# A change to a kernel

A Trainium2 kernel in raw Bass. Each change is traced through the code before it is run; then its result is given, and at the end why.

## The inputs

From the reference program:

~~~python
D_MODEL = 1024
BATCH = 1
SEQ = 1024
DEPTH = 2
N_META = 16
CHUNK = 64
META_PAD = CHUNK - N_META
D_MIX = D_MODEL
LRU_WIDTH = D_MIX // 2
LRU_HEADS = 8
LRU_HEAD_DIM = LRU_WIDTH // LRU_HEADS
LRU_C = 8.0
CONV_WIDTH = 4
CONV_LEFT = 2
CONV_RIGHT = CONV_WIDTH - 1 - CONV_LEFT
GLA_WIDTH = D_MIX - LRU_WIDTH
GLA_HEADS = 4
GLA_DV = GLA_WIDTH // GLA_HEADS
GLA_DK = GLA_DV // 2
GLA_RANK = 16
GLA_GATE_NORM = 16.0
D_FF = 4 * D_MODEL
EPS = 1e-6
IN_WIDTHS = [LRU_WIDTH, LRU_WIDTH,
             GLA_HEADS * GLA_DK, GLA_HEADS * GLA_DK,
             GLA_WIDTH, GLA_WIDTH,
             GLA_RANK, GLA_RANK]
D_IN = int(sum(IN_WIDTHS))
IN_SPLITS = [int(s) for s in np.cumsum(IN_WIDTHS)[:-1]]
kernel_name = "bidir_hymba_rglru_gla_block"
_drawn_inputs = setup_inputs
def setup_inputs(seed: int = 0) -> dict:
    key = jax.random.key(seed)
    ks = iter(jax.random.split(key, 40))
    nrm = lambda shape, scale: jax.random.normal(next(ks), shape, jnp.float32) * scale
    gain = lambda shape: 1.0 + nrm(shape, 0.05)
    def lam(shape):
        u = jax.random.uniform(next(ks), shape, jnp.float32, 0.9, 0.999)
        s = u ** (1.0 / LRU_C)
        return jnp.log(s) - jnp.log1p(-s)
    L = DEPTH
    return {
        "x": nrm((BATCH, SEQ, D_MODEL), 1.0),
        "meta_tokens": nrm((N_META, D_MODEL), 1.0),
        "norm_mix_pre": gain((L, D_MODEL)),
        "norm_mix_post": gain((L, D_MODEL)),
        "norm_mlp_pre": gain((L, D_MODEL)),
        "norm_mlp_post": gain((L, D_MODEL)),
        "w_in": nrm((L, D_MODEL, D_IN), D_MODEL ** -0.5),
        "conv_w": nrm((L, CONV_WIDTH, LRU_WIDTH), CONV_WIDTH ** -0.5),
        "conv_b": nrm((L, LRU_WIDTH), 0.01),
        "lru_wa_f": nrm((L, LRU_HEADS, LRU_HEAD_DIM, LRU_HEAD_DIM), LRU_HEAD_DIM ** -0.5),
        "lru_ba_f": nrm((L, LRU_WIDTH), 0.01),
        "lru_wx_f": nrm((L, LRU_HEADS, LRU_HEAD_DIM, LRU_HEAD_DIM), LRU_HEAD_DIM ** -0.5),
        "lru_bx_f": nrm((L, LRU_WIDTH), 0.01),
        "lru_lambda_f": lam((L, LRU_WIDTH)),
        "lru_wa_b": nrm((L, LRU_HEADS, LRU_HEAD_DIM, LRU_HEAD_DIM), LRU_HEAD_DIM ** -0.5),
        "lru_ba_b": nrm((L, LRU_WIDTH), 0.01),
        "lru_wx_b": nrm((L, LRU_HEADS, LRU_HEAD_DIM, LRU_HEAD_DIM), LRU_HEAD_DIM ** -0.5),
        "lru_bx_b": nrm((L, LRU_WIDTH), 0.01),
        "lru_lambda_b": lam((L, LRU_WIDTH)),
        "gla_wg_f": nrm((L, GLA_RANK, GLA_HEADS * GLA_DK), GLA_RANK ** -0.5),
        "gla_bg_f": nrm((L, GLA_HEADS * GLA_DK), 0.1),
        "gla_wg_b": nrm((L, GLA_RANK, GLA_HEADS * GLA_DK), GLA_RANK ** -0.5),
        "gla_bg_b": nrm((L, GLA_HEADS * GLA_DK), 0.1),
        "gla_head_norm": gain((L, GLA_WIDTH)),
        "w_out": nrm((L, D_MIX, D_MODEL), D_MIX ** -0.5),
        "w_mlp_up": nrm((L, D_MODEL, D_FF), D_MODEL ** -0.5),
        "w_mlp_down": nrm((L, D_FF, D_MODEL), D_FF ** -0.5),
    }
def setup_inputs(seed=0):
    import zlib
    import numpy as np
    out = dict(_drawn_inputs(seed))
    spreads = {}
    factors = {'lru_ba_f': 51.006,
     'lru_bx_f': 34.426,
     'lru_ba_b': 47.313,
     'lru_bx_b': 31.446,
     'gla_bg_f': 3.101,
     'gla_bg_b': 3.131}
    for name, (base, spread) in spreads.items():
        noise = np.random.default_rng([zlib.crc32(name.encode()), seed]).standard_normal(out[name].shape)
        drawn = base * np.exp(spread * noise) if base else spread * noise
        out[name] = __import__('jax').numpy.asarray(drawn.astype(out[name].dtype))
    for name, factor in factors.items():
        out[name] = (out[name] * factor).astype(out[name].dtype)
    return out
~~~

## The kernel

This version passes the check below. Parts that the changes do not touch are left out, as marked.

~~~python
import concourse.bass as bass
from concourse import mybir
from contextlib import ExitStack
from dataclasses import dataclass
L = 2
D = 1024
N_META, SEQ = 16, 1024
NT = N_META + SEQ
NB, BN = 3, 348
NP = NB * BN
KT = D // 128
LW, LT = 512, 4
# ... lines 13 to 15 left out
F_TILES, GROUPS, GT = 32, 8, 4
# ... lines 17 to 19 left out
U_OUT, U_MLP = 20, 28
UNITS = U_MLP + 8 * GROUPS
PAIRS = UNITS // 2
# ... lines 23 to 38 left out
PRODUCTS = 7
# ... lines 40 to 45 left out
PARTS = 2 * PRODUCTS
# ... lines 47 to 60 left out
ROW_PARTS = ((0, 4), (6, 4), (4, 2))
# ... lines 62 to 110 left out
def units_before_last(l): return U_MLP + 8 * (GROUPS - 1) - 4 * counted_last(l)
# ... lines 112 to 117 left out
def trunk_kernel(nc, x_in, w_units, w_zg, w_gates, w_decay, params, h_out):
# ... lines 119 to 122 left out
    with ctx:
# ... lines 124 to 128 left out
        w_raw = sb("w_raw", [128, 2, 8, 128])
# ... lines 130 to 191 left out
        wslots = (w_hl[:, 0], w_hl[:, 1], w_third, w_fourth, *w_out)
# ... lines 193 to 196 left out
        raws = (w_raw[:, 0], w_raw[:, 1], *(r[:, :, :] for r in r_extra))
# ... lines 198 to 221 left out
        w_rounded = sem("w_rounded")
        w_ready = sem("w_ready")
# ... lines 224 to 274 left out
        def _(sp):
            sp.sem_inc(w_ready, 2)
# ... lines 277 to 284 left out
            def pair(l, i, count=None):
                for s in range(2):
                    sp.wait_ge(w_ready, (l * PAIRS + (i if count is None else count)) * 2 + s + 1)
                    sp.dma_start(w_raw[:, s], w_units[l, i * 2 + s]).then_inc(w_loaded[s], 16)
            def middle_group(l, g):
                first, count = U_MLP + 8 * g, U_MLP // 2 + 4 + 2 * (g - 1)
                pair(l, U_MLP // 2 + 4 * g + 1, count + 1)
# ... lines 292 to 294 left out
                for s in range(2):
                    sp.wait_ge(w_ready, (l * PAIRS + count + 2) * 2 + s + 1)
# ... lines 297 to 299 left out
                for s, part in ((0, W_S2), (1, W_S3)):
                    sp.wait_ge(wpart_ready, PRODUCTS * (g - 1) + part + 1)
                    sp.dma_start(w_raw[:, s], w_units[l, first + 8 + s]).then_inc(w_loaded[s], 16)
            for l in range(L):
# ... lines 304 to 306 left out
                        load_x(n)
                else:
                    sp.wait_ge(mm_done, FIRST + done(l - 1, J_SG[0]))
                sp.dma_start(zg_raw[:, :, :], w_zg[l]).then_inc(zgw_loaded, 16)
                sp.dma_start(gates_raw[:, :, :], w_gates[l, 0]).then_inc(gatew_loaded, 16)
                sp.dma_start(decay_w[:, :], w_decay[l].rearrange("h r n -> (h r) n")).then_inc(decayw_loaded, 16)
                pair(l, 1)
                for t in range(1, LT):
                    sp.wait_ge(gates_ready, l * LT + t)
                    sp.dma_start(gates_raw[:, :, :], w_gates[l, t]).then_inc(gatew_loaded, 16)
                    pair(l, t + 1)
                if l < SEVEN:
                    with sp.Fori(LT + 1, PAIRS) as i:
                        pair(l, i)
                else:
                    with sp.Fori(LT + 1, U_MLP // 2 + 5) as i:
                        pair(l, i)
                    with sp.Fori(1, GROUPS - 1) as g:
                        middle_group(l, g)
                    for i in range(PAIRS - 3, PAIRS):
                        pair(l, i, i - 2 * MIDDLE)
        @block.gpsimd
        def _(pool):
            nc.gpsimd.memset(ones[:, :], 1.0).then_inc(const_step, 1)
            nc.gpsimd.memset(ident[:, :], 0.0).then_inc(const_step, 1)
            nc.gpsimd.memset(reset[:, :], 1.0).then_inc(const_step, 1)
            nc.gpsimd.memset(eps[:, :], EPS).then_inc(const_step, 1)
            pool.wait_ge(const_step, 4)
            nc.gpsimd.memset(reset[:, 0:NT + 1:C], 0.0).then_inc(const_step, 1)
            nc.gpsimd.affine_select(out=ident[:, :], in_=ident[:, :], compare_op=ALU.not_equal, fill=1.0,
                                    base=0, pattern=[[-1, 128]], channel_multiplier=1).then_inc(const_step, 1)
            nc.gpsimd.memset(T[0][0:C, 0:C], 1.0).then_inc(const_step, 1)
            pool.wait_ge(const_step, 7)
            nc.gpsimd.affine_select(out=T[0][0:C, 0:C], in_=T[0][0:C, 0:C], compare_op=ALU.is_gt, fill=0.0,
                                    base=0, pattern=[[-1, C]], channel_multiplier=1).then_inc(const_step, 1)
            pool.wait_ge(const_step, 8)
            nc.gpsimd.tensor_copy(later[:, :, :], T[0][0:C, 0:C].unsqueeze(1).to_broadcast([C, HEADS, C]))\
                .then_inc(const_ready, 1)
            pool.wait_ge(par_loaded, 16)
            def split(l, i, s, before, slot):
                unit = (l * PAIRS + i) * 2 + s
                pool.wait_ge(w_loaded[s], 16 * (l * PAIRS + i + 1))
                pool.wait_ge(mm_done, FIRST + before)
                pool.sem_inc(waited_pool, 1)
                nc.gpsimd.tensor_scalar(slot[:, 0], w_raw[:, s], 1.0, 1.0, ALU.mult, ALU.mult).then_inc(w_rounded, 1)
                pool.wait_ge(w_rounded, unit + 1)
                nc.gpsimd.tensor_tensor(slot[:, 1], w_raw[:, s], slot[:, 0].bitcast(f32), ALU.subtract).then_inc(w_ready, 1)
            def split_pair(l, i, before0, before1, slots=(0, 1)):
                for s, before in ((0, before0), (1, before1)):
                    split(l, i, s, before, wslots[slots[s]])
            def ups(l, g):
                i0 = U_MLP // 2 + 4 * g
                split_pair(l, i0, done(l, j_down(g - 1, 5)), done(l, j_down(g - 1, 7)))
                split_pair(l, i0 + 1, done(l, j_up(g, 0)), done(l, j_up(g, 1)))
            def downs(l, g, before0, before1):
                i0 = U_MLP // 2 + 4 * g
                split_pair(l, i0 + 2, before0, before1)
                split_pair(l, i0 + 3, done(l, j_down(g, 1)), done(l, j_down(g, 3)))
            def rounded(l, g, part, before):
                raw = (0, 2, 3, 2, 0, 1, 3)[part]
                if part == W_A11:
                    pool.wait_ge(quarter_loaded[0], 16 * g)
                elif part == W_A12:
                    pool.wait_ge(quarter_loaded[3], 32 * g - 16)
                elif part == W_A22:
                    pool.wait_ge(quarter_loaded[3], 32 * g)
                else:
                    pool.wait_ge(wsum_made, 4 * (g - 1) + {W_S1: SUM_S1, W_S2: SUM_S2, W_S3: SUM_S3, W_S4: SUM_S4}[part] + 1)
                before()
                pool.sem_inc(waited_pool, 1)
                nc.gpsimd.tensor_scalar(wslots[W_SLOT[part]][:, 0], raws[raw], 1.0, 1.0, ALU.mult, ALU.mult).then_inc(wpart_hi, 1)
            def middle_group(l, g):
                def products(n):
                    return lambda: pool.wait_ge(part_done, (PARTS - 1) * (g - 1) + 2 * n)
                def jobs(j):
                    return lambda: pool.wait_ge(mm_done, FIRST + done(l, j))
                def up(i, before):
                    count = U_MLP // 2 + 4 + 2 * (g - 1) + i // 2
                    s = i % 2
                    pool.wait_ge(w_loaded[s], 16 * (l * PAIRS + count + 1))
# ... lines 387 to 394 stand in the diff
                rounded(l, g, W_S1, jobs(j_up(g, 2)))
                rounded(l, g, W_A12, jobs(j_up(g, 3)))
                rounded(l, g, W_S4, products(1))
                rounded(l, g, W_S2, products(2))
                rounded(l, g, W_S3, products(3))
                rounded(l, g, W_A22, products(4))
                up(4, products(5))
                up(5, products(6))
            def split_gates(l, t):
                pool.wait_ge(gatew_loaded, 16 * (l * LT + t + 1))
                pool.wait_ge(mm_done, FIRST + (done(l, j_lru(t - 1, 3)) if t > 0 else l * NJ))
                pool.sem_inc(waited_pool, 1)
                nc.gpsimd.tensor_scalar(gates_hl[:, 0], gates_raw[:, :, :], 1.0, 1.0, ALU.mult, ALU.mult).then_inc(gates_hi, 1)
                pool.wait_ge(gates_hi, l * LT + t + 1)
                nc.gpsimd.tensor_tensor(gates_hl[:, 1], gates_raw[:, :, :], gates_hl[:, 0].bitcast(f32), ALU.subtract)\
                    .then_inc(gates_ready, 1)
            for l in range(L):
                if l > 0:
                    split(l, 0, 0, done(l - 1, j_down(GROUPS - 1, 1)), wslots[0])
                    pool.wait_ge(acc_done, total(adds, l - 1, 1) + whole_adds(l - 1, 1) + LATE[l - 1][1])
                    split(l, 0, 1, done(l - 1, j_down(GROUPS - 1, 3)), wslots[1])
                else:
                    for s in range(2):
                        pool.wait_ge(w_loaded[s], 16)
                        nc.gpsimd.tensor_scalar(wslots[s][:, 0], w_raw[:, s], 1.0, 1.0, ALU.mult, ALU.mult).then_inc(w_rounded, 1)
                pool.wait_ge(zgw_loaded, 16 * (l + 1))
                pool.sem_inc(waited_pool, 1)
                nc.gpsimd.tensor_scalar(zg_hl[:, :, 0], zg_raw[:, :, :], 1.0, 1.0, ALU.mult, ALU.mult).then_inc(zgw_step, 1)
                pool.wait_ge(zgw_step, l + 1)
                nc.gpsimd.tensor_tensor(zg_hl[:, :, 1], zg_raw[:, :, :], zg_hl[:, :, 0].bitcast(f32), ALU.subtract)\
                    .then_inc(zgw_ready, 1)
                split(l, 1, 0, done(l, j_gate(0)), wslots[1])
                split_gates(l, 0)
                split(l, 1, 1, done(l, j_x(0)), wslots[0])
                split(l, 2, 0, done(l, j_v(0)), wslots[1])
                split_gates(l, 1)
                split(l, 2, 1, done(l, j_x(1)), wslots[0])
                split(l, 3, 0, done(l, j_gate(1)), wslots[1])
                split(l, 3, 1, done(l, j_v(1)), wslots[0])
                split_gates(l, 2)
                split(l, 4, 0, done(l, j_x(2)), wslots[1])
                split(l, 4, 1, done(l, j_gate(2)), wslots[0])
                split(l, 5, 0, done(l, j_v(2)), wslots[1])
                split_gates(l, 3)
                split(l, 5, 1, done(l, j_x(3)), wslots[0])
                split_pair(l, 6, done(l, j_gate(3)), done(l, j_v(3)), (1, 0))
                split_pair(l, 7, done(l, J_Q[0]), done(l, J_Q[1]), (1, 0))
                split_pair(l, 8, done(l, J_K[0]), done(l, J_K[1]), (1, 0))
                split_pair(l, 9, done(l, J_SG[0]), done(l, J_SG[1]), (1, 0))
                split_pair(l, U_OUT // 2, done(l, J_SG[2]), done(l, J_SG[3]), (1, 0))
                pool.wait_ge(x_lo, l * X_PER + NX + LT)
                split_pair(l, U_OUT // 2 + 1, done(l, J_SG[3]), done(l, J_SG[3]), (4, 5))
                split_pair(l, U_OUT // 2 + 2, done(l, J_O + 1), done(l, J_O))
                split_pair(l, U_OUT // 2 + 3, done(l, J_O + 1), done(l, J_O + 1), (2, 3))
                split_pair(l, U_MLP // 2, done(l, J_O + 2), done(l, J_O + 3), (4, 5))
                split(l, U_MLP // 2 + 1, 0, done(l, J_O + 4), wslots[0])
                pool.wait_ge(x_lo, l * X_PER + NX + LT + HEADS + behind_mixer(l).pieces)
                split(l, U_MLP // 2 + 1, 1, done(l, J_O + 5), wslots[1])
                downs(l, 0, done(l, j_up(0, 2)), done(l, j_up(0, 3)))
                g = GROUPS - 1
                if l < SEVEN:
                    with pool.Fori(1, GROUPS - 1) as g:
                        ups(l, g)
                        downs(l, g, done(l, j_up(g, 2)), done(l, j_up(g, 3)))
                    g = GROUPS - 1
                    ups(l, g)
                else:
                    split_pair(l, U_MLP // 2 + 4, done(l, j_down(0, 5)), done(l, j_down(0, 7)))
# ... lines 463 to 468 stand in the diff
                    split_pair(l, U_MLP // 2 + 4 * g + 3, done(l, J_O + 6), done(l, J_O + 7), (2, 3))
                else:
                    split(l, units_before_last(l) // 2 + 2, 0, done(l, j_down(g - 1, 7)), wslots[2])
                    pool.wait_ge(y_summed, 8)
                    split(l, units_before_last(l) // 2 + 2, 1, done(l, J_O + 7), wslots[3])
                    split_pair(l, units_before_last(l) // 2 + 3, done(l, j_up(g, 2)), done(l, j_up(g, 3)))
        @block.tensor
        def _(pe):
            def product(out, w, xs, first, last, t=FULL):
                for n, (wp, xp) in enumerate(((w[0], xs[0]), (w[0], xs[1]), (w[1], xs[0]))):
                    for b in range(t.nb):
                        ins = nc.tensor.matmul(out[:, b, 0:t.width(b)], wp, xp[:, t.used(b)],
                                               start=first and n == 0, stop=last and n == 2)
                return ins
            def wslot(s, k):
                return wslots[s][:, 0, k, :], wslots[s][:, 1, k, :]
            def xtile(k):
                return X[:, k, 0, :], X[:, k, 1, :]
            def take_set(l, j):
                pe.wait_ge(ps_free[j % 2], FIRST + l * SET_JOBS[j % 2] + j // 2)
            def unit_job(l, unit, s, jp, jx, out=None):
                pe.wait_ge(w_ready, l * UNITS + unit + 3)
                pe.wait_ge(ps_free[jp % 2], FIRST + l * SET_JOBS[jp % 2] + jx)
                t = behind_mixer(l)
                for k in range(KT):
                    ins = product(ps(jp, t=t) if out is None else out, wslot(s, k), xtile(k), k == 0, k == KT - 1, t)
                ins.then_inc(mm_done, 1)
            def take_sum_bank(l, norm, b):
                pe.wait_ge(sum_read, sum_index(l, norm, b) + 1)
            def add_piece(l, norm, n, sbase):
                t, b, first, last = of_norm(l, norm), n // QT, n % QT == 0, n % QT == QT - 1
                if first:
                    take_sum_bank(l, norm, b)
                if sbase == 0:
                    pe.wait_ge(sq_added, n + 1)
                    nc.tensor.matmul(sum_bank(l, norm, b), ones[:, :], sq(t, n)[:, 0, :], start=first, stop=last)\
                        .then_inc(sum_done if last else sq_read, 1)
                    return
                pe.wait_ge(sq_h, sbase + n + 1)
                nc.tensor.matmul(sum_bank(l, norm, b), ones[:, :], sq(t, n)[:, 0, :], start=first, stop=False)
                nc.tensor.matmul(sum_bank(l, norm, b), ones[:, :], sq(t, n)[:, 1, :], start=False, stop=last)\
                    .then_inc(sum_done if last else sq_read, 1)
            def first_pair(l, norm, unit, j, slots, xbase, sbase, last_sum):
                t = of_norm(l, norm)
                def hi_passes(u, b, k, parts=(0, 1)):
                    w = wslot(slots[u], k)
                    for n in parts:
                        nc.tensor.matmul(ps(j + u, t=t)[:, b, 0:t.width(b)], w[n], xtile(k)[0][:, t.used(b)], start=k == 0 and n == 0, stop=False)
                def lo_pass(u, b, k):
                    return nc.tensor.matmul(ps(j + u, t=t)[:, b, 0:t.width(b)], wslot(slots[u], k)[0], xtile(k)[1][:, t.used(b)],
                                            start=False, stop=k == KT - 1)
                for n in range(t.pieces):
                    m, b = piece(n)
                    late = b == t.nb - 1
                    lag = [k - QT for k in (m, m + 1) if k >= QT] if late else [m, m + 1]
                    at_start = n == 0 and sbase == 0
                    if at_start:
                        take_set(l, j)
                        take_set(l, j + 1)
                        for u in range(2):
                            pe.wait_ge(w_rounded, u + 1)
                            pe.wait_ge(x_hi, xbase + n + 1)
                            for k in (m, m + 1):
                                hi_passes(u, b, k, (0,))
                        for u in range(2):
                            pe.wait_ge(w_ready, u + 3)
                            for k in (m, m + 1):
                                hi_passes(u, b, k, (1,))
                    else:
                        if n == 0:
                            pe.wait_ge(w_ready, l * UNITS + unit + 3)
                            take_set(l, j)
                        pe.wait_ge(x_hi, xbase + n + 1)
                        for k in (m, m + 1):
                            hi_passes(0, b, k)
                        if n == 0:
                            pe.wait_ge(w_ready, l * UNITS + unit + 1 + 3)
                            take_set(l, j + 1)
                        for k in lag:
                            hi_passes(1, b, k)
# ... lines 549 to 563 left out
            def by_blocks(l, phase, units, slots, xs, sums):
                t, late, j0, first_block = projected_tokens(l, phase), LATE[l][phase], j_late(l, phase), total(blocks, l, phase)
                per_unit, last_k = late // len(units), len(xs) - 1
                def job(b, u, ks):
                    q = b * late + u
                    if ks[0] == 0:
# ... lines 570 to 577 left out
                        if b == 0 and u % per_unit == 0:
                            pe.wait_ge(w_ready, l * UNITS + units[u // per_unit] + 3)
# ... lines 580 to 620 left out
            def down_unit(l, g, i):
                s, t = i % 2, behind_mixer(l)
                pe.wait_ge(w_ready, l * UNITS + U_MLP + 8 * g + 4 + i + 3)
# ... lines 624 to 636 left out
            def middle_group(l, g):
                for i in range(GT):
                    count = U_MLP + 8 + 4 * (g - 1) + i
                    unit_job(l, count, i % 2, J_MLP + i, (J_MLP + i) // 2 + 6 * g, up_banks(i))
                for part in range(PRODUCTS):
# ... lines 642 to 645 left out
                    for h in range(2):
# ... lines 647 to 660 left out
                        if n < PARTS - 1:
# ... lines 662 to 666 left out
            def to_rows(l, h, part):
# ... lines 668 to 672 left out
                first, count = ROW_PARTS[part]
                for i in range(count):
                    ins = nc.tensor.transpose(banks[0:C, 6 + n % 2, i * DV:(i + 1) * DV], vT[:, h, chunk(first + i)], ident[:, :])
                ins.then_inc(g_vt, 1)
            def unit_with(l, unit, j, hooks):
                pe.wait_ge(w_ready, l * UNITS + unit + 3)
# ... lines 679 to 685 left out
            def gla(l, xbase):
# ... lines 687 to 757 left out
                def gate_part(h, k):
                    if k == 0:
                        pe.wait_ge(w_ready, l * UNITS + U_SG + h + 3)
# ... lines 761 to 775 left out
                for c in range(NC):
# ... lines 777 to 782 left out
                    elif c == 7:
                        pe.wait_ge(w_ready, l * UNITS + U_OUT + 3)
# ... lines 785 to 792 left out
                pe.wait_ge(w_ready, l * UNITS + U_OUT + 1 + 3)
# ... lines 794 to 803 left out
            for l in range(L):
# ... lines 805 to 834 left out
                first_pair(l, PRE_MLP, U_MLP, J_MLP, (4, 5), xbase + NX + LT + HEADS, l * 2 * NX + NX, (l, 0, behind_mixer(l).nb - 1))
                unit_job(l, U_MLP + 2, 0, J_MLP + 2, (J_MLP + 2) // 2)
                unit_job(l, U_MLP + 3, 1, J_MLP + 3, (J_MLP + 3) // 2)
                for i in range(4):
                    down_unit(l, 0, i)
                if l < SEVEN:
                    with pe.Fori(1, GROUPS - 1) as g:
                        for i in range(GT):
                            unit_job(l, U_MLP + 8 * g + i, i % 2, J_MLP + i, (J_MLP + i) // 2 + 6 * g)
# ... lines 844 to 849 left out
                for i in range(GT):
                    if l == SEVEN and i == 1:
                        pe.wait_ge(part_added, 12 * (GROUPS - 1))
                    unit_job(l, units_before_last(l) + i, i % 2, j_up(g, i), j_up(g, i) // 2)
# ... lines 854 to 856 left out
                by_blocks(l, 1, range(units_before_last(l) + GT + first, units_before_last(l) + 2 * GT), (0, 1, 2, 3)[first:] if l < L - 1 else (2, 3, 0, 1),
# ... lines 858 to 862 left out
        def _(act):
# ... lines 864 to 985 left out
            for l in range(L):
# ... lines 987 to 1035 left out
                def values_out(first_row, last_row):
                    for n in range(first_row, last_row):
                        h, (first, count) = n // len(ROW_PARTS), ROW_PARTS[n % len(ROW_PARTS)]
                        act.wait_ge(g_vt, l * NR + n + 1)
                        nc.scalar.activation(v_tok[0:C, first:first + count, h * DV:(h + 1) * DV],
                                             banks[0:C, 6 + n % 2, 0:count * DV].rearrange("p (c v) -> p c v", v=DV), ACT.Copy)\
# ... lines 1042 to 1134 left out
                def middle_group(g):
# ... lines 1136 to 1140 left out
                    def high(part, source):
# ... lines 1142 to 1145 left out
                        if part >= X_B22:
                            act.wait_ge(part_done, (PARTS - 1) * (g - 1) + 2 * (part - 3) + 2)
# ... lines 1148 to 1185 left out
        def _(dve):
# ... lines 1187 to 1232 left out
            def split_lo(l, gain, n, xbase, t):
                m, b = piece(n)
                dve.wait_ge(x_hi, xbase + n + 1)
                for k in range(2):
                    ins = V.scalar_tensor_tensor(out=X[:, m + k, 1, t.cols(b)], in0=Y[:, m + k, t.cols(b)],
                                                 scalar=par[:, l, gain + m + k:gain + m + k + 1],
                                                 in1=X[:, m + k, 0, t.cols(b)].bitcast(f32), op0=ALU.mult, op1=ALU.subtract)
# ... lines 1240 to 1340 left out
            def first_weights_lo(s):
                dve.wait_ge(w_rounded, s + 1)
                V.tensor_tensor(wslots[s][:, 1], w_raw[:, s], wslots[s][:, 0].bitcast(f32), ALU.subtract).then_inc(w_ready, 1)
# ... lines 1344 to 1354 left out
            for l in range(L):
# ... lines 1356 to 1394 left out
                def branch_split(t):
# ... lines 1396 to 1400 left out
                    V.tensor_tensor(xc_hl[:, 1, :], xc[:, :], xc_hl[:, 0, :].bitcast(f32), ALU.subtract).then_inc(xc_split, 1)
# ... lines 1402 to 1422 left out
                def decay_sums(n):
# ... lines 1424 to 1426 left out
                    V.tensor_tensor(d_n, d_n, log_term, ALU.subtract).then_inc(decay_step, 1)
# ... lines 1428 to 1439 left out
                    V.tensor_tensor(d_n.rearrange("p (c t) -> p c t", t=C), by_chunk,
                                    b_mid[:, n, :].unsqueeze(2).to_broadcast([128, NC, C]), ALU.subtract).then_inc(d_ready, 1)
# ... lines 1442 to 1476 left out
                V.tensor_tensor(fac[:, 0:2, :], b_tot[:, 0:2, :], b_mid[:, 0:2, :], ALU.subtract).then_inc(fac_step, 1)
                V.tensor_tensor(fac[:, 2:4, :], b_tot[:, 2:4, ::-1], b_mid[:, 2:4, ::-1], ALU.subtract).then_inc(fac_step, 1)
# ... lines 1479 to 1518 left out
                def lru_lo(t):
                    dve.wait_ge(x_hi, xbase + t + 1)
                    V.tensor_tensor(X[:, t, 1, 0:kept.n], gg[:, t, kept.valid()], X[:, t, 0, 0:kept.n].bitcast(f32), ALU.subtract)\
# ... lines 1522 to 1536 left out
                def head_lo(h):
                    dve.wait_ge(x_hi, xbase + LT + h + 1)
                    V.tensor_tensor(X[:, LT + h, 1, 0:kept.n], qi[:, slot(h), kept.valid()], X[:, LT + h, 0, 0:kept.n].bitcast(f32), ALU.subtract)\
# ... lines 1540 to 1544 left out
                    if c == 7:
                        lru_lo(0)
                    if c >= 1:
                        out_normed(c - 1)
                    if c + 1 < NC:
                        select(c + 1)
                    if c == 8:
                        lru_lo(2)
                    out_copy(c)
                    if c == 7:
                        lru_lo(1)
                    if c == 8:
                        lru_lo(3)
                out_normed(NC - 1)
                dve.wait_ge(oy_ready, (l + 1) * NC)
                dve.sem_inc(ps_free[J_CHUNKS[0] % 2], len(J_CHUNKS))
                out_gated(0)
                for h in range(1, HEADS):
                    out_gated(h)
                    head_lo(h - 1)
                head_lo(HEADS - 1)
                projected(l, 0, J_O, False)
                update(l, 0, P_GMIXPOST)
                def group(g, jd, lows, last_group=False):
                    def relu(i):
                        jp = J_MLP + i
                        dve.wait_ge(mm_done, FIRST + jd + i + 1)
                        if i >= 2:
                            dve.wait_ge(act_sq, l * F_TILES + g * GT + i - 1)
                        V.scalar_tensor_tensor(out=blk(T[i % 2], kept), in0=ps(jp, t=kept), scalar=0.0, in1=blk(rs, kept),
                                               op0=ALU.max, op1=ALU.mult).then_inc(ps_free[jp % 2], 1)
                    def hidden_lo(i):
                        dve.wait_ge(a_hi, lows + i + 1)
                        V.tensor_tensor(act_lo[:, i, kept.all()], T[2 + i % 2][:, kept.all()], act_hi[:, i, kept.all()].bitcast(f32), ALU.subtract)\
                            .then_inc(a_lo, 1)
                    for i in range(GT):
                        relu(i)
                        if last_group:
                            hidden_lo(i)
                            sum_parts(i)
                        elif i >= 1:
                            hidden_lo(i - 1)
                    if not last_group:
                        hidden_lo(GT - 1)
                def down_sum(m, jd, first):
                    jp = J_MLP + GT + m
                    dve.wait_ge(mm_done, FIRST + jd + GT + m + 1)
                    if first:
                        ins = V.tensor_copy(blk(Y[:, m, :], kept), ps(jp, t=kept))
                    else:
                        ins = V.tensor_tensor(blk(Y[:, m, :], kept), ps(jp, t=kept), blk(Y[:, m, :], kept), ALU.add)
                    ins.then_inc(ps_free[jp % 2], 1)
                def middle_group(g):
                    def relu(i):
                        jp = J_MLP + i
                        dve.wait_ge(mm_done, FIRST + l * NJ + J_MLP + 12 * g + i + 1)
                        V.scalar_tensor_tensor(out=blk(hid[i // 2][:, i % 2, :], kept), in0=up_banks(i), scalar=0.0, in1=blk(rs, kept),
                                               op0=ALU.max, op1=ALU.mult).then_inc(ps_free[jp % 2], 1)
                    def weights_sum(out, a, b, op):
                        V.tensor_tensor(raws[out], raws[a], raws[b], op).then_inc(wsum_made, 1)
                    def weights_low(part, raw):
                        slot = wslots[W_SLOT[part]]
                        dve.wait_ge(wpart_hi, PRODUCTS * (g - 1) + part + 1)
                        V.tensor_tensor(slot[:, 1], raws[raw], slot[:, 0].bitcast(f32), ALU.subtract).then_inc(wpart_ready, 1)
                    def hidden_difference(out, a, b):
                        V.tensor_tensor(quarter[out], quarter[a], quarter[b], ALU.subtract).then_inc(xsum_made, 1)
                    def low(part, source):
                        dve.wait_ge(xpart_hi, PRODUCTS * (g - 1) + part + 1)
                        V.tensor_tensor(sum_lo[X_SLOT[part]][:, :, :], quarter[source], sum_hi[X_SLOT[part]][:, :, :].bitcast(f32), ALU.subtract)\
                            .then_inc(xpart_lo, 1)
                    def add_part(n):
                        part, h = n // 2, n % 2
                        if n < PARTS - 1:
                            dve.wait_ge(part_done, (PARTS - 1) * (g - 1) + n + 1)
                        else:
                            dve.wait_ge(mm_done, FIRST + l * NJ + J_MLP + 12 * g + 12)
                        to = (Z1[h][:, :, :], Z5[h][:, :, :], out_quarter(0, 0, h), out_quarter(0, 1, h), Z6[h][:, :, :],
                              out_quarter(1, 1, h), out_quarter(1, 0, h))[part]
                        ins = V.tensor_tensor(to, part_banks(n), to, ALU.add)
                        if n in (SET_A, SET_B):
# ... lines 1625 to 1633 stand in the diff
                    dve.wait_ge(quarter_loaded[2], 16 * g)
                    dve.wait_ge(quarter_loaded[1], 16 * g)
                    weights_sum(2, 1, 2, ALU.add)
                    weights_sum(1, 0, 1, ALU.subtract)
                    relu(2)
                    dve.wait_ge(wsum_made, 4 * (g - 1) + SUM_S1 + 1)
                    weights_sum(0, 2, 0, ALU.subtract)
                    weights_low(W_S1, 2)
                    dve.wait_ge(quarter_loaded[3], 32 * g - 16)
                    dve.wait_ge(wsum_made, 4 * (g - 1) + SUM_S2 + 1)
                    dve.wait_ge(wpart_ready, PRODUCTS * (g - 1) + W_S1 + 1)
                    weights_sum(2, 3, 0, ALU.subtract)
                    relu(3)
                    weights_low(W_A12, 3)
                    add_part(0)
                    low(X_B21, (1, 0))
                    add_part(1)
                    low(X_B22, (1, 1))
                    weights_low(W_S4, 2)
                    add_part(2)
                    hidden_difference((0, 1), (1, 1), (0, 1))
                    add_part(3)
                    dve.wait_ge(xsum_made, 4 * (g - 1) + SUM_T1 + 1)
                    hidden_difference((0, 0), (1, 1), (0, 0))
                    low(X_T2, (0, 0))
                    add_part(4)
                    weights_low(W_S2, 0)
                    dve.wait_ge(xsum_made, 4 * (g - 1) + SUM_T2 + 1)
                    hidden_difference((1, 0), (1, 0), (0, 0))
                    add_part(5)
                    add_part(6)
                    low(X_T3, (0, 1))
                    weights_low(W_S3, 1)
                    add_part(7)
# ... lines 1668 to 1675 stand in the diff
                    h = i
                    z1, z5, z6 = (z[h][:, :, :] for z in (Z1, Z5, Z6))
                    c11, c12, c21, c22 = (out_quarter(a, b, h) for a in range(2) for b in range(2))
                    V.tensor_tensor(z6, z6, z1, ALU.add).then_inc(z_summed, 1)
                    V.tensor_tensor(c11, c11, z1, ALU.add).then_inc(y_summed, 1)
                    V.tensor_tensor(c12, c12, z5, ALU.add).then_inc(y_summed, 1)
                    dve.wait_ge(z_summed, 3 * h + 1)
                    V.tensor_tensor(c22, c22, z6, ALU.add).then_inc(y_summed, 1)
                    dve.wait_ge(y_summed, 4 * h + 3)
                    V.tensor_tensor(c12, c12, z6, ALU.add).then_inc(z_summed, 1)
                    V.tensor_tensor(c21, c21, c22, ALU.add).then_inc(z_summed, 1)
                    dve.wait_ge(z_summed, 3 * h + 3)
                    V.tensor_tensor(c22, c22, z5, ALU.add).then_inc(y_summed, 1)
                dve.wait_ge(rs_ready, sum_index(l, PRE_MLP, kept.nb))
                group(0, l * NJ + J_MLP, l * F_TILES)
                dve.wait_ge(h_stored, 16 * (2 * NX * l + kept.pieces))
                for m in range(KT):
                    down_sum(m, l * NJ + J_MLP, True)
                if l < SEVEN:
                    with dve.Fori(1, GROUPS - 1) as g:
                        group(g, l * NJ + J_MLP + 12 * g, l * F_TILES + g * GT)
                        for m in range(KT):
                            down_sum(m, l * NJ + J_MLP + 12 * g, False)
                else:
                    for z in (*Z1, *Z5, *Z6):
                        V.memset(z[:, :, :], 0.0).then_inc(z_zeroed, 1)
                    dve.wait_ge(ps_free[j_down(0, 7) % 2], FIRST + l * SET_JOBS[j_down(0, 7) % 2] + j_down(0, 7) // 2 + 1)
                    dve.wait_ge(ps_free[j_down(0, 6) % 2], FIRST + l * SET_JOBS[j_down(0, 6) % 2] + j_down(0, 6) // 2 + 1)
                    for h in range(2):
                        V.tensor_tensor(out_quarter(1, 0, h), out_quarter(1, 0, h), out_quarter(1, 1, h), ALU.subtract).then_inc(y_spread, 1)
                    dve.wait_ge(z_zeroed, 6)
                    dve.wait_ge(y_spread, 2)
                    with dve.Fori(1, GROUPS - 1) as g:
                        middle_group(g)
                    dve.wait_ge(part_added, 12 * (GROUPS - 1))
                group(GROUPS - 1, l * NJ + j_up(GROUPS - 1, 0), lows_before_last(l), l == L - 1)
                projected(l, 1, j_down(GROUPS - 1, 0), True)
                update(l, 1, P_GMLPPOST)
def kernel(**inputs):
    import numpy as np
    import concourse.bacc as bacc
    from concourse.bass_utils import run_bass_kernel_spmd
    a = {k: np.asarray(v) for k, v in inputs.items()}
    tokens = np.concatenate([a["meta_tokens"], a["x"][0]], axis=0)
    x_in = np.zeros((KT, 128, NP), np.float32)
    x_in[:, :, :NT] = tokens.T.reshape(KT, 128, NT)
    def out_tile(w, c):
        return w[:, c:c + 128].reshape(KT, 128, 128).transpose(1, 0, 2)
    q0, k0, v0, g0, z0 = 2 * LW, 2 * LW + 256, 2 * LW + 512, 2 * LW + 1024, 2 * LW + 1536
    w_units = np.empty((L, UNITS, 128, 8, 128), np.float32)
    w_gates = np.zeros((L, LT, 128, 4, 128), np.float32)
    w_decay = np.zeros((L, 2, 2 * RANK, 512), np.float32)
    w_zg = np.empty((L, 128, KT, 2 * RANK), np.float32)
    params = np.empty((128, L, N_LOADED), np.float32)
    for l in range(L):
        win, wout, up, down = a["w_in"][l], a["w_out"][l], a["w_mlp_up"][l], a["w_mlp_down"][l]
        columns = [c for t in range(LT) for c in (128 * t, LW + 128 * t, v0 + 128 * t)]
        columns += [q0, q0 + 128, k0, k0 + 128] + [g0 + 128 * h for h in range(4)]
        for u, c in enumerate(columns):
            w_units[l, u] = out_tile(win, c)
        for m in range(KT):
            w_units[l, U_OUT + m] = out_tile(wout, 128 * m)
        for g in range(GROUPS):
            for i in range(GT):
                w_units[l, U_MLP + 8 * g + i] = out_tile(up, 128 * (GT * g + i))
                if l == SEVEN and 0 < g < GROUPS - 1:
                    m, k = ((0, 0), (1, 0), (1, 1), (0, 1))[i]
                    w_units[l, U_MLP + 8 * g + GT + i] = down[512 * g + 256 * k:512 * g + 256 * (k + 1), 512 * m:512 * (m + 1)]\
                        .reshape(2, 128, 4, 128).transpose(1, 2, 0, 3).reshape(128, 8, 128)
                    continue
                w_units[l, U_MLP + 8 * g + GT + i] = down[512 * g:512 * (g + 1), 256 * i:256 * (i + 1)]\
                    .reshape(4, 128, 2, 128).transpose(1, 2, 0, 3).reshape(128, 8, 128)
        w_zg[l] = win[:, z0:z0 + 2 * RANK].reshape(KT, 128, 2 * RANK).transpose(1, 0, 2)
        for n, name in enumerate(("lru_wa_f", "lru_wx_f", "lru_wa_b", "lru_wx_b")):
            for head in range(8):
                r = 64 * (head % 2)
                w_gates[l, head // 2, r:r + 64, n, r:r + 64] = a[name][l, head]
        w_decay[l, :, :RANK, 0:256] = a["gla_wg_f"][l]
        w_decay[l, :, RANK:, 256:512] = a["gla_wg_b"][l]
        def put(at, v):
# ... lines 1756 to 1775 left out
~~~

## The check

Each version is built for the chip and then run in the instruction-level simulator with its race detector on. The run must end, and the outputs must be finite and agree with the reference within bounds. A version can fail by a data race, a semaphore race, a deadlock, NaN or inf, wrong values, a read of memory that it has not written, or a refusal by the build. The simulator fills memory that was never written with NaN and refuses most reads of bytes that still belong to an earlier tile.

## Change 1, to the kernel above

~~~diff
--- before.py
+++ after.py
@@ -387,8 +387,6 @@
                     before()
                     pool.sem_inc(waited_pool, 1)
                     nc.gpsimd.tensor_scalar(wslots[s][:, 0], w_raw[:, s], 1.0, 1.0, ALU.mult, ALU.mult).then_inc(w_rounded, 1)
-                    pool.wait_ge(w_rounded, (l * PAIRS + count) * 2 + s + 1)
-                    nc.gpsimd.tensor_tensor(wslots[s][:, 1], w_raw[:, s], wslots[s][:, 0].bitcast(f32), ALU.subtract).then_inc(w_ready, 1)
                 up(2, jobs(j_up(g, 0)))
                 rounded(l, g, W_A11, jobs(j_down(g - 1, 7)))
                 up(3, jobs(j_up(g, 1)))
@@ -463,6 +461,7 @@
                     with pool.Fori(1, GROUPS - 1) as g:
                         middle_group(l, g)
                     g = GROUPS - 1
+                    pool.wait_ge(w_ready, l * UNITS + units_before_last(l) + 2 + 2)
                     split_pair(l, units_before_last(l) // 2 + 1, done(l, j_up(g, 0)), done(l, j_up(g, 1)))
                 if l < L - 1:
                     split_pair(l, U_MLP // 2 + 4 * g + 2, done(l, j_up(g, 2)), done(l, j_up(g, 3)))
@@ -1625,9 +1624,15 @@
                             ins.then_inc(ps_free[n - SET_A], 4)
                         else:
                             ins.then_inc(part_added, 1)
+                    def unit_low(i):
+                        s, count = i % 2, U_MLP // 2 + 4 + 2 * (g - 1) + i // 2
+                        dve.wait_ge(w_rounded, (l * PAIRS + count) * 2 + s + 1)
+                        V.tensor_tensor(wslots[s][:, 1], w_raw[:, s], wslots[s][:, 0].bitcast(f32), ALU.subtract).then_inc(w_ready, 1)
                     relu(0)
+                    unit_low(2)
                     weights_low(W_A11, 0)
                     relu(1)
+                    unit_low(3)
                     low(X_B11, (0, 0))
                     hidden_difference((0, 0), (0, 1), (0, 0))
                     low(X_T1, (0, 0))
@@ -1668,8 +1673,13 @@
                     add_part(8)
                     low(X_T4, (1, 0))
                     weights_low(W_A22, 3)
-                    for n in range(9, PARTS):
-                        add_part(n)
+                    add_part(9)
+                    add_part(10)
+                    unit_low(4)
+                    add_part(11)
+                    add_part(12)
+                    unit_low(5)
+                    add_part(13)
                 def sum_parts(i):
                     if l < SEVEN or i > 1:
                         return
~~~

### Trace

1. Hunks in order.
 - Pool `up`: drops the self-wait on `w_rounded` and the subtract that wrote `wslots[s][:, 1]` and raised `w_ready`.
 - Pool exit: adds a wait on `w_ready` before the `split_pair` that follows the middle loop.
 - DVE: new `unit_low(i)` waits `w_rounded`, writes `wslots[s][:, 1]` from `w_raw[:, s]` and raises `w_ready`. It is called for 2 and 3 after `relu(0)` and `relu(1)`.
 - DVE tail: `add_part` 9 to 13 is unrolled, with `unit_low(4)` after 10 and `unit_low(5)` after 12.

2. Numbers. `if l < L - 1` uses uncompressed unit counts for every layer but the last, so the `else` branch belongs to l = 1. U_MLP = 28. For g = 1, `count` is 14+4+0+i//2, so i = 2,3 gives pair 19 (units 38, 39) and i = 4,5 gives pair 20 (units 40, 41). For g = 3 the pairs are 23 and 24. For g = 6 they are 29 and 30, the last units being 60 and 61. All values below omit the base l*UNITS. After unit u, `w_ready` is u+3 (2 from SP plus u+1) and `w_rounded` is u+1.

3. Is the DVE wait the right threshold? `(l * PAIRS + count) * 2 + s + 1` is 39 for unit 38, the value the Pool raises when it has rounded that unit. It is the expression of the removed wait. Inside the loop the Pool alone raises `w_rounded`, once per unit, so no other producer can meet it.

4. Operands. `unit_low` has the shape of `first_weights_lo` and `weights_low`: two SBUF inputs and one SBUF output, [128, 8, 128], with `slot[:, 0].bitcast(f32)`. Both inputs are whole 128-partition tiles, so they start in the same quadrant, and the engine change costs no space.

5. Does the subtract read landed data? The Pool waits `w_loaded[s]`, rounds and raises `w_rounded`; DVE waits on that. The DMA and the high half therefore both reach DVE. PE reads both halves after `w_ready`, which DVE raises after that wait, so the Pool's high write reaches PE through the chain.

6. Could `wslots[s][:, 1]` be overwritten while PE reads it? Unit 38 goes in slot 0 after the Pool's `jobs(j_up(g, 0))`, and unit 39 in slot 1 after `jobs(j_up(g, 1))`. Units 40 and 41 follow `products(5)` and `products(6)`, 10 and 12 finished parts. The guards stand before the rounding and so before DVE's write too. Later use of slot 0 waits on `jobs(j_up(g, 2))` or another PE completion, which itself needed unit 38's `w_ready`. `W_SLOT` is left out, but the guards of `rounded` are unchanged.

7. Could `w_raw` be refilled under DVE's read? SP's quarter load into slot s waits `(l * PAIRS + count + 2) * 2 + s + 1`; g = 1, s = 0 gives 41, exactly unit 38 finished. That increment now comes from the subtract on DVE, after the Pool's read. For units 40 and 41 the next trip's `pair` has count 21: it waits 43 and 44, the values after those subtracts. The refill is held.

8. Deadlock at the top of a trip? PE job 0 uses unit 36, then `relu(0)`; the Pool's `up(2)` needs that same job, and `unit_low(2)` follows. SP then loads A11, the Pool rounds it, and `weights_low(W_A11, 0)` proceeds. `relu(1)` needs job 1 (unit 37). `up(3)` needs job 1 and its load, issued by the earlier `pair`. `unit_low(3)` follows, and only afterwards does DVE wait `quarter_loaded[1]`, whose load needs unit 39. PE jobs 2 and 3 need units 38 and 39, with `ps_free` from `relu(0)` and `relu(1)`, both earlier on DVE. No cycle. Lines 292 to 294 on SP are left out, but they follow the `pair` that feeds both units, and DVE already waited for A11 at this place.

9. Deadlock at the tail? The loads of units 40 and 41 need W_S2 and W_S3 low halves, issued on DVE before `add_part(7)`. `up(4)` needs 13(g-1)+10 in `part_done`, already seen by `add_part(9)`. `up(5)` needs 12, and `add_part(12)` has seen 13. The Pool's preceding `rounded(W_A22)` needs 8 parts. Every input of `unit_low(4)` and `unit_low(5)` is therefore available without a later DVE instruction. `add_part(13)` waits on `mm_done` of part 13; PE can finish it with the adds up to 12 behind it. Lines 642 to 666, PE's bank waits, are left out, but the order of adds is unchanged.

10. Mixed producers of `w_ready` at loop exit. Pool unit 62 waits on `j_up(7, 0)`, which proves only unit 60, so DVE's 61 could be pending. The added wait is `units_before_last(l) + 2 + 2`. Six middle groups save 4 units each: 28+56-24 = 60, agreeing with pair 30 of step 2. The threshold is 64, the value after unit 61, so both DVE increments precede the Pool's. The Pool has already issued `up(5)`, so this wait can be met.

11. Mixed producers at loop entry. Pool raises units 36 and 37, then DVE raises 38. Can DVE's increment meet PE's wait for 40, meant for unit 37? `up(2)` waits only on job 0 and `w_loaded[0]`, and that load's threshold 39 proves only unit 36. So the order hangs on the Pool: its subtract of 37 precedes its rounding of 38. The Trainium skill's GPSIMD page says each core starts instruction N+1 after finishing its share of N, and that an instruction completes when all eight cores are done; the later one cannot complete first. DVE waits on the later one's `w_rounded`. The order holds on that ground, with no semaphore wait to repeat it.

12. Between trips all `w_ready` increments are DVE's, in queue order 38, 39, 40, 41, and the skill names that queue strict FIFO. Each PE job also needs its own unit before the next slot is refilled.

13. Weighing. No data hazard or cycle was found. The riskiest new access is DVE's increment of `w_ready` for unit 38 right after the Pool's for unit 37, closed by `dve.wait_ge(w_rounded, ...)` on the Pool's later instruction. At exit the new Pool wait closes the matching case. The arithmetic is the same subtraction on another engine. The forecast is a pass, with a semaphore race at loop entry as the residual risk.

Verdict before the run: it passes the check (chance of passing: 83 in 100).

### Result

The version passed the check. It also gave the right result on a Trainium2 chip.

## Why change 1 passed

A near version failed with a semaphore race:

~~~text
SemaphoreRace: Pool (I-1190) increments semaphore 103:w_ready from 156 to 157 and is not ordered after SP (I-384)'s wait for it >= 156, which can be met by DVE (I-13419) (incremented it to 156) and also by this update: on hardware the wait may pass after either.
~~~

From that version to this one:

~~~diff
--- before.py
+++ after.py
@@ -462,4 +462,5 @@
                         middle_group(l, g)
                     g = GROUPS - 1
+                    pool.wait_ge(w_ready, l * UNITS + units_before_last(l) + 2 + 2)
                     split_pair(l, units_before_last(l) // 2 + 1, done(l, j_up(g, 0)), done(l, j_up(g, 1)))
                 if l < L - 1:
~~~

Around the middle loop the change splits `w_ready` between two producers: DVE raises it in `unit_low`, and Pool raises it again in the `split_pair` after the loop. The exit is where the near version broke.

With l = 1 the base is 92. DVE's `unit_low(5)` at g = 6 handles unit 61 and raises `w_ready` to 92+61+3 = 156. Pool's first split after the loop handles unit 62 and raises it to 157. That split waits for its load and for `done(l, j_up(g, 0))`, and both show only that unit 60 is ready.

The near version differs only by lacking the added wait. Its message names this pair: Pool's step to 157 against DVE's to 156, with SP waiting for 156. That SP wait is likely the one in `pair` before unit 63 is loaded into `w_raw[:, 1]` (`MIDDLE` is not printed). Pool's increment could stand in for DVE's while DVE was still reading that buffer.

`pool.wait_ge(w_ready, l * UNITS + units_before_last(l) + 2 + 2)` is 92+60+4 = 156, so Pool cannot add until DVE's last increment has landed. Before the change one engine made both increments. The deciding rule, drawn from the message and from the pass of the repair, is that an increment which could also meet a wait must be ordered after that wait or after the increment meant to meet it.

The trace in hindsight. Step 10 decided it: unit 62's guard "proves only unit 60", and the threshold 64 without the base is 156 with it, the value in the message. It tested the order of the increments but did not name the SP wait that suffers.

Step 13 ranked the loop entry as riskier than the exit; the near run failed at the exit, where the wait that step 13 counted on was missing. Step 11's doubt about units 37 and 38 rests on Pool's completion order. The pass settles that for the checker, and the correct chip result agrees without proving it.

Steps 6, 8 and 9 lean on left-out lines (`W_SLOT`, the quarter loads, PE's bank waits); the passing run closes their deadlock and data-race doubts in the simulator.

To carry over. When increments of one counting semaphore move to another engine for part of a loop, compute the value at each hand-over and check that the next producer is ordered after the last increment of the previous one or after each wait that its increment could also meet, since a guard on an earlier unit's consumer is not enough.
